# A change to a kernel

A Trainium2 kernel in raw Bass. Each change is traced through the code before it is run; then its result is given, and at the end why.

## The inputs

From the reference program:

~~~python
D_MODEL = 1024
BATCH = 1
SEQ = 512
DEPTH = 2
MEM_LEN = 256
D_FF = ((8 * D_MODEL // 3 + 255) // 256) * 256
D_MIX = D_MODEL
W_A = 3 * D_MIX // 8
W_B = 3 * D_MIX // 8
W_C = D_MIX - W_A - W_B
RG_BLOCK = 64
RG_HEADS = W_A // RG_BLOCK
RG_CONV_K = 4
RG_C = 8.0
GLA_HEADS = 4
GLA_DV = W_B // GLA_HEADS
GLA_DK = GLA_DV // 2
GLA_RANK = 16
GLA_TAU = 16.0
GLA_CHUNK = 64
CONV_K = 31
CONV_GROUPS = 4
XA_HEADS = 4
XA_HEAD_DIM = D_MODEL // XA_HEADS
ALPHA = (2.0 * DEPTH) ** 0.25
BETA = (8.0 * DEPTH) ** -0.25
EPS = 1e-5
SPLIT_SIZES = (W_A, W_A, GLA_HEADS * GLA_DK, GLA_HEADS * GLA_DK, W_B, W_B, GLA_RANK, 2 * W_C)
N_IN_COLS = 2 * W_A + 2 * GLA_HEADS * GLA_DK + 2 * W_B + GLA_RANK + 2 * W_C
kernel_name = "hybrid_rglru_gla_conformer_deepnorm"
~~~

The reference program's inputs, by name, type and shape:

~~~text
x: float32 [1, 512, 1024]
mem: float32 [1, 256, 1024]
ffn1_w_in: float32 [2, 1024, 5632]
ffn1_w_out: float32 [2, 2816, 1024]
ln1_g: float32 [2, 1024]
ln1_b: float32 [2, 1024]
mix_w_in: float32 [2, 1024, 2448]
rg_conv_w: float32 [2, 4, 384]
rg_conv_b: float32 [2, 384]
rg_w_r: float32 [2, 6, 64, 64]
rg_b_r: float32 [2, 384]
rg_w_i: float32 [2, 6, 64, 64]
rg_b_i: float32 [2, 384]
rg_lambda: float32 [2, 384]
gla_w_gate: float32 [2, 16, 192]
gla_b_gate: float32 [2, 192]
gla_norm_g: float32 [2, 96]
cv_dw_w: float32 [2, 31, 256]
cv_dw_b: float32 [2, 256]
cv_gn_g: float32 [2, 256]
cv_gn_b: float32 [2, 256]
mix_w_out: float32 [2, 1024, 1024]
ln2_g: float32 [2, 1024]
ln2_b: float32 [2, 1024]
xa_w_q: float32 [2, 1024, 1024]
xa_w_kv: float32 [2, 1024, 2048]
xa_w_o: float32 [2, 1024, 1024]
ln3_g: float32 [2, 1024]
ln3_b: float32 [2, 1024]
ffn2_w_in: float32 [2, 1024, 5632]
ffn2_w_out: float32 [2, 2816, 1024]
ln4_g: float32 [2, 1024]
ln4_b: float32 [2, 1024]
~~~

## The kernel

This version passes the check below. Parts that the changes do not touch are left out, as marked.

~~~python
import concourse.bass as bass
from concourse import mybir
from contextlib import ExitStack
F32 = mybir.dt.float32
F32R = mybir.dt.float32r
U32 = mybir.dt.uint32
ALU = mybir.AluOpType
ACT = mybir.ActivationFunctionType
AX = mybir.AxisListType
LAYERS = 2
SEQ = 512
D = 1024
MEM = 256
D_FF = 2816
P = 128
KT = D // P
FT = D_FF // P
TT = SEQ // P
ALPHA = (2.0 * LAYERS) ** 0.25
EPS = 1e-5
W_A, W_B, W_C = 384, 384, 256
AT, CT = W_A // P, W_C // P
RG_K, CONV_K = 4, 31
HEADS, DK, DV, RANK, CHUNK = 4, 48, 96, 16, 64
NCHUNK = SEQ // CHUNK
LR_ROW = DV
DVT = 3
MIXK = AT + HEADS + CT
# ... lines 29 to 47 stand in the diff
    return (layer * SLOTS + s) % SPLIT
HALF = SEQ // 2
HALVES = (slice(0, HALF), slice(HALF, SEQ))
# ... lines 51 to 68 left out
def raw_part(layer, n, k, h=0):
# ... lines 70 to 79 left out
def out_bank(layer, f, m, h=0):
    if norm_of(layer, f):
        return 1 if h else 2 + m % 2
    return 3 if h else m % 2
def x_count(layer, n, k, h=0):
# ... lines 85 to 102 left out
MIX_STEPS = [("xa", 0, 0, None), ("xa", 1, 1, None), ("xa", 2, 0, None),
             ("cg", 0, 1, None), ("ca", 0, 2, None), ("k", 0, 0, ("xa", 2)),
             ("k", 1, 1, ("cg", 0)), ("q", 0, 0, ("k", 0)), ("q", 1, 1, ("k", 1)),
# ... lines 106 to 118 stand in the diff
        return 3
    return HEADS if s - S_MIX in [MIX_SLOT["g", j] for j in range(DVT)] else 1
def raw_count(n):
    return 16 * sum(pieces(i % SLOTS) for i in range(n % RAW, n + 1, RAW))
# ... lines 123 to 126 left out
EV = {e: n + 1 for n, e in enumerate(EVAC)}
MIX_ORDER = [("r", 0), ("r", 1), ("r", 2), ("h", 0), ("h", 1), ("h", 2), ("h", 3),
             ("c", 0), ("c", 1)]
MIXED = [("r", 0), ("r", 1), ("r", 2), ("h", 0), ("h", 1), ("h", 2), ("c", 0), ("c", 1)]
# ... lines 131 to 133 left out
U_SPACE = 1088
SHIFT = U_SPACE + KT * MEM - 6 * SEQ
U_BANK = (6, 7, 4, 5)
def hybrid_decoder(nc, x_in, mem_in, consts_in, vecs_in, mats_in, w_in1, w_out1, w_in2, w_out2,
                   w_mix, w_v, w_mixout, w_kv, w_q, w_o, out):
    ctx = ExitStack()
    with ctx:
        def sb(name, shape, dt=F32):
            return ctx.enter_context(nc.sbuf_tensor(name, shape, dt))
        def sem(name):
            return ctx.enter_context(nc.semaphore(name))
# ... lines 145 to 147 left out
        raw = sb("raw", [P, RAW, UNITS * P])
        w_hi = sb("w_hi", [P, SPLIT, UNITS * P], F32R)
        w_lo = sb("w_lo", [P, SPLIT, UNITS * P], F32R)
        work = sb("work", [P, 4, SEQ])
# ... lines 152 to 160 left out
        with ExitStack() as part:
            h_hi = part.enter_context(nc.sbuf_tensor("h_hi", [P, FT, SEQ], F32R))
            h_lo = part.enter_context(nc.sbuf_tensor("h_lo", [P, FT, SEQ], F32R))
        with ExitStack() as part:
            tmp = part.enter_context(nc.sbuf_tensor("tmp", [P, 2 * FT * SEQ], F32))
        def overlay(name, at, shape):
            with ExitStack() as part:
                part.enter_context(nc.sbuf_tensor("before_" + name, [P, at], F32))
                return part.enter_context(nc.sbuf_tensor(name, shape, F32R))
# ... lines 170 to 185 left out
        region_end = ctx.enter_context(nc.sbuf_tensor("region", [P, 2 * FT * SEQ], F32))
        psum = ctx.enter_context(nc.psum_tensor("psum", [P, 8, SEQ], F32))
        act_hi, act_lo = acts_hi[:, :, 0:SEQ], acts_lo[:, :, 0:SEQ]
        RAW_Z = {0: (acts_hi, acts_lo), 2: (z2_hi, z2_lo), 3: (acts_hi, acts_lo)}
        NORMED = {0: (x0_hi, x0_lo), 1: (act_hi, act_lo), 2: (act_hi, act_lo), 3: (x3_hi, x3_lo)}
# ... lines 191 to 197 left out
        def bank(b, rows=P, cols=SEQ):
            return psum[0:rows, b, 0:cols]
        zsum, zsqsum = work[:, 0, :], work[:, 1, :]
        def zsq(m):
            return work[:, 2 + m % 2, :]
# ... lines 203 to 219 left out
        mem_raw = tmp[:, U_SPACE:U_SPACE + KT * MEM].rearrange("p (k m) -> p k m", k=KT)
# ... lines 221 to 248 left out
        def mixed_tile(k):
            kind, i = MIXED[k]
            return {"r": XC, "c": CC, "h": OO}[kind][i]
        consts_loaded = sem("consts_loaded")
        x_loaded = [sem(f"x_loaded{part}") for part in range(4)]
        vectors_loaded, mem_loaded = sem("vectors_loaded"), sem("mem_loaded")
        raw_loaded = [sem(f"raw_loaded{j}") for j in range(RAW)]
        w_hi_made = sem("w_hi_made")
        slot_split = sem("slot_split")
        slot_multiplied = sem("slot_multiplied")
# ... lines 259 to 261 left out
        gate_silu = sem("gate_silu")
        h_made = sem("h_made")
        h_split = sem("h_split")
# ... lines 265 to 270 left out
        half_done = sem("half_done")
# ... lines 272 to 284 left out
        rg_scanned = sem("rg_scanned")
# ... lines 286 to 317 left out
        def _(sp):
            def begin(layer, s):
                n = layer * SLOTS + s
                if n >= RAW:
                    sp.wait_ge(slot_split, n - RAW + 1)
                return raw[:, n % RAW, 0:slot_width(s)], raw_loaded[n % RAW]
            def rows(dram, n):
                return dram[bass.ds(n, 1)].rearrange("a p n -> (a p) n")
            def by_tile(t):
                return t.rearrange("p (k c) -> p k c", c=P)
            def load(dram, layer, s, i, per_layer):
                to, loaded = begin(layer, s)
                sp.dma_start(to, rows(dram, layer * per_layer + i)).then_inc(loaded, 16)
# ... lines 331 to 336 stand in the diff
                to, loaded = begin(layer, s)
                to, key, low = by_tile(to), by_tile(mix_tile(layer, "k", 0)), by_tile(
                    mix_tile(layer, "g", 0))
                sp.dma_start(to[:, :, 0:DK], key[:, :, 0:DK]).then_inc(loaded, 16)
                sp.dma_start(to[:, :, CHUNK:P], key[:, :, CHUNK:P]).then_inc(loaded, 16)
                sp.dma_start(to[:, :, DK:CHUNK],
                             low[:, :, LR_ROW:LR_ROW + RANK]).then_inc(loaded, 16)
            def head_gates(layer, s, j):
                to, loaded = begin(layer, s)
                for h in range(HEADS):
                    sp.dma_start(by_tile(to)[:, :, h * 32:(h + 1) * 32],
                                 by_tile(mix_tile(layer, "g", h))[:, :, j * 32:(j + 1) * 32]
                                 ).then_inc(loaded, 16)
            def mixed_weights(layer, s, m):
                to, loaded = begin(layer, s)
                src = rows(w_mixout, layer * KT + m)
                sp.dma_start(to[:, 0:AT * P], src[:, 0:AT * P]).then_inc(loaded, 16)
                for h in range(HEADS):
                    sp.dma_start(by_tile(to[h * 32:(h + 1) * 32, AT * P:(AT + DVT) * P]),
                                 src[0:DV, (AT + h) * P:(AT + h + 1) * P].rearrange(
                                     "(j i) c -> i j c", j=DVT)).then_inc(loaded, 16)
                sp.dma_start(to[:, (AT + DVT) * P:MIXT * P],
# ... lines 359 to 373 stand in the diff
                        head_gates(layer, S_MIX + s, i)
                    else:
                        load(w_mix, layer, S_MIX + s, MIX_AT[kind, i], len(MIX_TILES))
                stage(w_kv, layer, S_K, 8, 16)
                for m in range(KT):
                    mixed_weights(layer, S_MIXOUT + m, m)
                stage(w_kv, layer, S_V, 8, 16, 8)
# ... lines 381 to 387 stand in the diff
                    sp.dma_start(out[:, k:k + 2, HALVES[h]],
                                 x[:, k:k + 2, HALVES[h]]).then_inc(out_stored, 16)
            sp.wait_ge(out_stored, 128)
        @block.gpsimd
        def _(pool):
            def split(layer, s):
                n = layer * SLOTS + s
                pool.wait_ge(w_hi_made, n + 1)
                width = slot_width(s)
                nc.gpsimd.tensor_tensor(w_lo[:, n % SPLIT, 0:width], raw[:, n % RAW, 0:width],
                                        w_hi[:, n % SPLIT, 0:width].bitcast(F32),
                                        ALU.subtract).then_inc(slot_split, 1)
            def split_first_x():
                for k in range(KT):
                    pool.wait_ge(x_hi_made, k + 1)
                    nc.gpsimd.tensor_tensor(act_lo[:, k, :], x[:, k, :],
                                            act_hi[:, k, :].bitcast(F32),
# ... lines 405 to 421 left out
            def slots(layer, s0, s1):
                for s in range(s0, s1):
                    split(layer, s)
            for layer in range(0, LAYERS):
# ... lines 426 to 430 left out
                slots(layer, 4 if layer else 2, S_MIX)
                after_norm(layer, S_MIX, layer, 0)
                slots(layer, S_MIX + 4, S_K + 2)
                for k in range(AT):
                    split(layer, S_K + 2 + k)
                    pool.wait_ge(mixed_hi, layer * MIXT + k + 1)
                    nc.gpsimd.tensor_tensor(act_lo[:, k, :], mixed_tile(k),
                                            act_hi[:, k, :].bitcast(F32),
                                            ALU.subtract).then_inc(mixed_split, 1)
                slots(layer, S_K + 2 + AT, S_IN[1])
                after_norm(layer, S_IN[1], layer, 2)
                slots(layer, S_IN[1] + 4, SLOTS)
        @block.tensor
        def _(pe):
# ... lines 445 to 448 left out
            def weight(r, u):
                return w_hi[:, r, u * P:(u + 1) * P], w_lo[:, r, u * P:(u + 1) * P]
            def act(k):
                return act_hi[:, k, :], act_lo[:, k, :]
            def hi_ready(layer, s):
                pe.wait_ge(w_hi_made, layer * SLOTS + s + 1)
            def slot_ready(layer, s):
                pe.wait_ge(slot_split, layer * SLOTS + s + 1)
            def tile_of(layer, s, o, operand, n, start=True, stop=True, hi_arrived=None,
                        lo_arrived=None):
                r = ring(layer, s)
                hi_ready(layer, s)
                for k in range(n):
                    hi = weight(r, k)[0]
                    b_hi, b_lo = operand(k)
                    if hi_arrived:
                        hi_arrived(k)
                    nc.tensor.matmul(o, hi, b_hi, start=start and k == 0, stop=False)
                    if lo_arrived:
                        lo_arrived(k)
                    nc.tensor.matmul(o, hi, b_lo, start=False, stop=False)
                slot_ready(layer, s)
                for k in range(n):
                    last = nc.tensor.matmul(o, weight(r, k)[1], operand(k)[0],
                                            start=False, stop=stop and k == n - 1)
                last.then_inc(slot_multiplied, 1)
            def tokens_of(layer, s, n, outs, a_hi, a_lo, width, k0, summed=None):
                r = ring(layer, s)
                hi_ready(layer, s)
                for u in range(n):
                    for t, o in enumerate(outs):
                        for a in (a_hi, a_lo):
                            nc.tensor.matmul(o, a[:, k0 + u, t * P:(t + 1) * P],
                                             w_hi[:, r, u * width:(u + 1) * width],
                                             start=k0 + u == 0 and a is a_hi, stop=False)
                slot_ready(layer, s)
                for t, o in enumerate(outs):
                    for u in range(n):
                        last = nc.tensor.matmul(o, a_hi[:, k0 + u, t * P:(t + 1) * P],
                                                w_lo[:, r, u * width:(u + 1) * width],
                                                start=False, stop=k0 + u == KT - 1)
                    if summed and t < len(outs) - 1:
                        last.then_inc(summed, 1)
                last.then_inc(slot_multiplied, 1)
            def first_pair(layer, s, n, hi_arrived, lo_arrived, act=act):
                slot_ready(layer, s)
                slot_ready(layer, s + 1)
                for k in range(n):
# ... lines 497 to 503 left out
                    for j in range(2):
                        last = nc.tensor.matmul(bank(j), weight(ring(layer, s + j), k)[0], b_lo,
                                                start=False, stop=k == n - 1)
                        if k == n - 1:
                            last.then_inc(slot_multiplied, 1)
# ... lines 509 to 514 left out
            def raw_pair(layer, s, x_layer, n):
                z_hi, z_lo = RAW_Z[n]
                def half(j, h, between=None):
# ... lines 518 to 532 left out
                slot_ready(layer, s)
                half(0, 0, lambda: stats_rest(x_layer, n, 1))
                half(0, 1).then_inc(slot_multiplied, 1)
                slot_ready(layer, s + 1)
                half(1, 0)
                half(1, 1).then_inc(slot_multiplied, 1)
            def second_pair(layer, s, outs, x_layer, n):
                x_hi, x_lo = NORMED[n]
                def hi_by_hi(h):
                    cols = HALVES[h]
                    for k in range(KT):
                        pe.wait_ge(x_hi_made, x_count(x_layer, n, k // 2 * 2 + 1, h))
                        nc.tensor.matmul(outs[0][:, cols], weight(ring(layer, s), k)[0],
                                         x_hi[:, k, cols], start=h == 0 and k == 0, stop=False)
                def lo_by_hi(h):
                    cols = HALVES[h]
                    for k in range(KT):
                        nc.tensor.matmul(outs[0][:, cols], weight(ring(layer, s), k)[1],
                                         x_hi[:, k, cols], start=False, stop=False)
                def hi_by_lo(h):
                    cols = HALVES[h]
                    for k in range(KT):
                        pe.wait_ge(x_split, x_count(x_layer, n, k // 2 * 2 + 1, h))
                        last = nc.tensor.matmul(outs[0][:, cols], weight(ring(layer, s), k)[0],
# ... lines 557 to 559 left out
                hi_ready(layer, s)
                pe.wait_ge(raw_sums_read, 2 * raw_norm(x_layer, n) + 1)
                for h in range(2):
                    hi_by_hi(h)
                    if h == 0:
                        hi_by_lo(0)
                        slot_ready(layer, s)
                    lo_by_hi(h)
                hi_by_lo(1).then_inc(slot_multiplied, 1)
                tile_of(layer, s + 1, outs[1], lambda k: (x_hi[:, k, :], x_lo[:, k, :]), KT)
            def column_means(o, sources, cols, start, stop):
                for source in sources:
                    last = nc.tensor.matmul(o, average, source[:, cols],
                                            start=start and source is sources[0],
                                            stop=stop and source is sources[-1])
# ... lines 575 to 591 left out
            def ffn(layer, f, n):
                base = layer * (2 * FT) + f * FT
                def pair(i):
                    s = S_IN[f] + 2 * i
                    outs = [bank(hidden_bank(layer, f, i, g)) for g in range(2)]
                    if raw and i == 1:
                        second_pair(layer, s, outs, *raw)
                        return
                    if raw and i == 2:
                        pe.wait_ge(raw_sums_read, 2 * raw_norm(*raw) + 2)
                    elif i >= 2:
                        pe.wait_ge(gate_silu, base + i - 1)
                        pe.wait_ge(h_made, base + i - 1)
                    if raw and not f and i == 3:
                        pe.wait_ge(x_returned, 2 * layer)
                    operand = normed if raw and not f and i == 2 else act
                    for g in range(2):
                        tile_of(layer, s + g, outs[g], operand, KT)
                def normed(k):
                    return x3_hi[:, k, :], x3_lo[:, k, :]
                raw = norm_of(layer, f)
                if raw:
                    raw_pair(layer, S_IN[f], *raw)
                else:
                    first_pair(layer, S_IN[f], KT, *first_x())
# ... lines 617 to 664 stand in the diff
                for m in range(m0, m1):
                    if m >= 2:
                        pe.wait_ge(z_added, z_count(layer, n, m - 2))
                    tile_of(layer, s0 + m, bank(m % 2), act, units)
            def mixer(layer):
                E = layer * EVACS
                def project(kind, i):
                    free = BANK_FREE[kind, i]
                    if free:
                        pe.wait_ge(evac, E + EV[free])
                    if (kind, i) == ("ca", 0):
                        pe.wait_ge(raw_sums_read, 2 * raw_norm(layer, 0) + 2)
                    if (kind, i) == ("ca", 1):
                        pe.wait_ge(xc_ready, layer * AT + AT)
                    if (kind, i) == ("k", 0):
                        pe.wait_ge(x_returned, 2 * layer + 1)
                    tile_of(layer, S_MIX + MIX_SLOT[kind, i], bank(MIX_BANK[kind, i]),
                            normed if (kind, i) == ("ca", 0) else act, KT)
# ... lines 683 to 697 left out
                            bank(6 + g), mats[0:CHUNK, (2 * AT + g) * P:][:, 0:P],
                            KK[0][0:CHUNK, :], start=True, stop=True)
                    last.then_inc(gla_gate_ready, 1)
# ... lines 701 to 710 stand in the diff
                    for t in range(TT):
                        for g in range(2):
                            last = nc.tensor.transpose(
# ... lines 714 to 778 left out
                def memory_key(m):
# ... lines 780 to 785 left out
                    tile_of(layer, S_K + m, bank((m + 1) % 2, P, MEM),
                            lambda k: (mem_hi[:, k, :], mem_lo[:, k, :]), KT)
                raw_pair(layer, S_MIX, layer, 0)
                second_pair(layer, S_MIX + 2, [bank(0), bank(1)], layer, 0)
# ... lines 790 to 836 left out
            def attention(layer):
# ... lines 838 to 912 left out
                first_pair(layer, S_AO, KT, context_arrived,
                           lambda k: pe.wait_ge(ctx_split, layer * KT + k + 1), ctx_operand)
                out_rest(layer, S_AO, 2, KT, ctx_operand, 2, KT - 2)
                def half_hi(m, o, cols):
                    for k in range(KT):
                        w = weight(ring(layer, S_AO + m), k)[0]
                        nc.tensor.matmul(o, w, q_hi[:, k, cols], start=k == 0, stop=False)
                        nc.tensor.matmul(o, w, q_lo[:, k, cols], start=False, stop=False)
                def half_lo(m, o, cols):
                    for k in range(KT):
                        last = nc.tensor.matmul(o, weight(ring(layer, S_AO + m), k)[1],
# ... lines 924 to 927 left out
                for m in range(KT - 2, KT):
                    pe.wait_ge(z_added, z_count(layer, 2, m - 2))
                    hi_ready(layer, S_AO + m)
                    half_hi(m, psum[:, m % 2, a], a)
                    slot_ready(layer, S_AO + m)
                    half_lo(m, psum[:, m % 2, a], a).then_inc(half_done, 1)
# ... lines 934 to 936 left out
                half_lo(KT - 2, psum[:, 2, b], b).then_inc(slot_multiplied, 1)
                stats_first(layer, 2, 1)
                half_hi(KT - 1, psum[:, 3, b], b)
                half_lo(KT - 1, psum[:, 3, b], b).then_inc(slot_multiplied, 1)
# ... lines 941 to 946 left out
        def _(act):
            A = nc.scalar.activation
            def vec(c, rows=P):
                return vecs[0:rows, c:c + 1]
            for part in range(4):
                act.dma_start(x[:, 2 * part:2 * part + 2, :],
                              x_in[:, 2 * part:2 * part + 2, :]).then_inc(x_loaded[part], 16)
            act.dma_start(consts[:, :], consts_in).then_inc(consts_loaded, 16)
# ... lines 955 to 967 stand in the diff
            w_hi_of(1)
# ... lines 969 to 974 stand in the diff
                if m == 0:
                    A(z_hi[:, :, SEQ:ROW],
                      vecs[:, c:c + 2 * KT].rearrange("p (w k) -> p k w", w=2), ACT.Copy)
# ... lines 978 to 999 left out
            def scaled(layer, n, k):
                affine(layer, n, k, slice(0, SEQ))
                act.drain()
                A(act_hi[:, k, :], x[:, k, :], ACT.Copy).then_inc(x_hi_made, 1)
            def scaled_pair(layer, n, h, k):
# ... lines 1005 to 1010 left out
                act.drain()
                A(act_hi[:, k:k + 2, cols], x[:, k:k + 2, cols], ACT.Copy).then_inc(x_hi_made, 2)
# ... lines 1013 to 1029 stand in the diff
                def affines(h, k):
                    affine(layer, n, k, HALVES[h])
                    affine(layer, n, k + 1, HALVES[h])
                def copied(h, k):
                    cols = HALVES[h]
                    A(hi[:, k:k + 2, cols], x[:, k:k + 2, cols], ACT.Copy).then_inc(x_hi_made, 2)
                def sums_of(j):
                    act.wait_ge(slot_multiplied, next_s + j + 1)
                    o = to(j)
                    A(sums[:, 2 * j:2 * j + 2], psum[:, 2 * j + 1, HALF:HALF + 2], ACT.Copy)
                    A(o[:, HALVES[0]], psum[:, 2 * j, HALVES[0]], ACT.Copy)
                    A(o[:, HALVES[1]], psum[:, 2 * j + 1, HALVES[0]],
# ... lines 1042 to 1052 stand in the diff
                copied(0, 0)
                copied(0, 2)
                square_of_mean(layer, n, 1)
                affines(0, 4)
                root(layer, n, 1)
                affines(0, 6)
                act.drain()
                copied(0, 4)
                copied(0, 6)
                for k in range(0, KT, 2):
                    affines(1, k)
                    act.drain()
# ... lines 1065 to 1071 stand in the diff
                silu_table()
            def returned(n, parts):
                for part in parts:
                    back, k = (act_hi, act_lo)[part // 4], part % 4 * 2
                    last = A(back[:, k:k + 2, :], NORMED[n][part // 4][:, k:k + 2, :], ACT.Copy)
                return last
            def ffn(layer, f, n):
                base = layer * (2 * FT) + f * FT
                s0 = layer * SLOTS + S_IN[f]
                raw = norm_of(layer, f)
                for i in range(FT):
                    if raw and i == 0:
                        act.wait_ge(raw_normed, raw_norm(*raw) + 1)
                        A(work[:, 0, :], work[:, 0, :], ACT.Silu,
                          bias=sums[:, 1:2]).then_inc(gate_silu, 1)
                        continue
                    w_hi_of(s0 + 2 * i + SPLIT)
                    if i >= 2:
                        act.wait_ge(h_made, base + i - 1)
                    if raw and not f and i == 1:
                        act.wait_ge(x_split, x_count(*raw, KT - 1, 1))
                        returned(3, range(0, 4))
                    A(work[:, i % 2, :], bank(hidden_bank(layer, f, i, 0)),
                      ACT.Silu).then_inc(gate_silu, 1)
                    w_hi_of(s0 + 2 * i + 1 + SPLIT)
                    if raw and not f and i == 1:
                        returned(3, range(4, 8)).then_inc(x_returned, 1)
                    if f == 0 and i in (4, 5):
                        decay_rates(layer, i - 4)
# ... lines 1101 to 1114 stand in the diff
                def square_b():
# ... lines 1116 to 1124 stand in the diff
                def l(n):
                    return lam[:, n * AT:(n + 1) * AT]
                if part == 0:
# ... lines 1128 to 1137 left out
            def mixer(layer):
                def read(kind, i):
                    step(layer, S_MIX + MIX_SLOT[kind, i])
                    return bank(MIX_BANK[kind, i])
                def l(n):
                    return lam[:, n * AT:(n + 1) * AT]
                def rg_sigmoids(t):
                    for g, (dst, c) in enumerate(((RR, V_BR), (II, V_BI))):
# ... lines 1146 to 1170 left out
                def memory_key(m):
                    step(layer, S_K + m)
                    A(k_st[:, m, :], bank((m + 1) % 2, P, MEM), ACT.Copy).then_inc(kv_read, 1)
                def hi(k):
                    kind, i = MIXED[k]
                    if kind == "r":
                        act.wait_ge(rg_mixed, layer * AT + i + 1)
                    if kind == "h":
                        act.wait_ge(head_mixed, layer * DVT + i + 1)
                    A(act_hi[:, k, :], mixed_tile(k), ACT.Copy).then_inc(mixed_hi, 1)
                act.wait_ge(x_split, x_count(layer, 0, KT - 1, 1))
                returned(0, range(0, 4))
                A(xa_pad[:, 2, RG_K - 1:], read("xa", 2), ACT.Copy).then_inc(evac, 1)
                returned(0, range(4, 6))
                A(CC[0], read("cg", 0), ACT.Sigmoid).then_inc(evac, 1)
                returned(0, range(6, 8)).then_inc(x_returned, 1)
                step(layer, S_MIX + MIX_SLOT["ca", 0])
                rg_sigmoids(0)
                rg_sigmoids(1)
                A(KK[0], read("k", 0), ACT.Copy).then_inc(evac, 1)
# ... lines 1191 to 1197 left out
                A(KK[1], read("k", 1), ACT.Copy).then_inc(evac, 1)
# ... lines 1199 to 1208 left out
                A(QQ[0], read("q", 0), ACT.Copy).then_inc(evac, 1)
                for t in range(AT):
                    A(RR[t], TH[t], ACT.Sqrt).then_inc(rg_factors, 1)
                for g in range(2):
                    act.wait_ge(gla_cum, layer * 2 + g + 1)
                    A(EB[g], bank(6 + g), ACT.Exp, scale=1 / 16)
                    A(KI[g], bank(6 + g), ACT.Exp, scale=-1 / 16)
                    if g:
                        A(QQ[1], read("q", 1), ACT.Copy).then_inc(evac, 1)
# ... lines 1218 to 1228 stand in the diff
                A(GG[1], read("g", 1), ACT.Silu).then_inc(evac, 1)
                act.wait_ge(gla_qk, layer * 2 + 2)
                A(GG[2], read("g", 2), ACT.Silu).then_inc(evac, 1)
                act.wait_ge(score_ready, layer * 2 + 2)
                act.wait_ge(mem_loaded, layer * 16 + 16)
                A(mem_hi, mem_raw, ACT.Copy).then_inc(mem_hi_made, 1)
                act.wait_ge(rg_scanned, layer * AT + AT)
# ... lines 1236 to 1265 left out
                for m in range(KT):
                    step(layer, S_MIXOUT + m)
                    square(layer, 1, m, m, slice(0, SEQ))
            def attention(layer):
                step(layer, S_V)
                step(layer, S_V + 1)
                square_of_mean(layer, 1, 0)
                root(layer, 1, 0)
                for k in range(KT):
                    if k in (0, 1, 3, 5):
                        step(layer, S_V + 2 + (k + 1) // 2)
                    scaled(layer, 1, k)
                    if k == 4:
                        for m in range(2):
                            A(v_st[:, m, 0:SEQ], bank(V_BANK[0] + m), ACT.Copy).then_inc(kv_read, 1)
                step(layer, S_V + 6)
                act.wait_ge(v_summed, layer * 2 + 2)
                A(v_st[:, 0, SEQ:], bank(V_BANK[1]), ACT.Copy).then_inc(kv_read, 1)
                step(layer, S_V + 7)
                A(v_st[:, 1, SEQ:], bank(V_BANK[1] + 1), ACT.Copy).then_inc(kv_read, 1)
                act.wait_ge(kv_split, layer * 2 + 2)
                def q_tile(m):
                    step(layer, S_Q + m)
                    A(q_hi[:, m, :], bank(m % 2), ACT.Copy).then_inc(q_hi_made, 1)
# ... lines 1290 to 1300 left out
                def turned(h):
# ... lines 1302 to 1304 left out
                    A(pT_hi[:, :, :], psum[:, 4:6, :], ACT.Copy).then_inc(pT_hi_made, 1)
                def context(h):
                    for e in range(2):
                        act.wait_ge(ctx_ready, layer * KT + 2 * h + e + 1)
                        A(q_hi[:, 2 * h + e, :], bank(6 + e), ACT.Copy).then_inc(ctx_hi_made, 1)
# ... lines 1310 to 1331 left out
                def square_b():
# ... lines 1333 to 1358 left out
        def _(dve):
# ... lines 1360 to 1371 left out
            def done(layer, s):
                dve.wait_ge(slot_multiplied, layer * SLOTS + s + 1)
# ... lines 1374 to 1384 left out
            def residual(layer, n, s0, per_tile, alpha, between=None, at=lambda m: m % 2):
                dve.drain()
                V.memset(work[:, 0:2, :], 0.0)
                if later(layer, n):
                    dve.wait_ge(vectors_loaded, (layer + 1) * VECTOR_LOADS * 16)
                for m in range(WHOLE[n]):
                    if between and m in between:
                        between[m]()
                    done(layer, s0 + (m + 1) * per_tile - 1)
                    V.scalar_tensor_tensor(x[:, m, :], x[:, m, :], alpha, bank(at(m)), ALU.mult,
                                           ALU.add).then_inc(z_added, 1)
                    if m == KT - 1:
                        return
                    dve.drain()
                    V.tensor_tensor(zsum, zsum, x[:, m, :], ALU.add)
                    dve.wait_ge(z_squared, z_count(layer, n, m))
                    V.tensor_tensor(zsqsum, zsqsum, zsq(m), ALU.add).then_inc(z_summed, 1)
                    if later(layer, n):
                        raw_lo(layer, n, m, 0, slice(0, SEQ))
# ... lines 1404 to 1462 left out
            def normed_sums(layer, n, j, to):
                dve.wait_ge(raw_sums_read, 2 * raw_norm(layer, n) + j + 1)
                t = to.rearrange("p (h s) -> p h s", h=2)
# ... lines 1466 to 1472 left out
            def ffn(layer, f, n):
                base = layer * (2 * FT) + f * FT
                raw = norm_of(layer, f)
                if raw:
                    normed_sums(*raw, 0, work[:, 0, :]).then_inc(raw_normed, 1)
                    normed_sums(*raw, 1, work[:, 3, :])
                    dve.drain()
                for i in range(FT):
                    h, hi, lo = work[:, 2 + i % 2, :], h_hi[:, i, :], h_lo[:, i, :]
                    done(layer, S_IN[f] + 2 * i + 1)
                    dve.wait_ge(gate_silu, base + i + 1)
                    if raw and i == 0:
                        V.scalar_tensor_tensor(h, work[:, 3, :], sums[:, 3:4], work[:, 0, :],
                                               ALU.add, ALU.mult).then_inc(h_made, 1)
                    else:
                        V.tensor_tensor(h, work[:, i % 2, :], bank(hidden_bank(layer, f, i, 1)),
                                        ALU.mult).then_inc(h_made, 1)
                    dve.drain()
                    V.tensor_copy(hi, h)
                    dve.drain()
# ... lines 1493 to 1504 stand in the diff
                def l(n):
                    return lam[:, n * AT:(n + 1) * AT]
# ... lines 1507 to 1529 left out
            def mixer(layer):
# ... lines 1531 to 1546 left out
                def gated_input(t):
                    done(layer, S_MIX + MIX_SLOT["ca", t])
# ... lines 1549 to 1564 left out
                def scanned(t):
# ... lines 1566 to 1573 left out
                    V.tensor_tensor_scan(XC[t], TH[t], RR[t], 0.0, ALU.mult,
                                         ALU.add).then_inc(rg_scanned, 1)
# ... lines 1576 to 1650 left out
                for t in range(2):
                    to = xa_pad[:, t, RG_K - 1:]
# ... lines 1653 to 1703 left out
            def attention(layer):
# ... lines 1705 to 1758 left out
                for m in range(KT - 2, KT):
                    dve.wait_ge(half_done, layer * HALF_TILES + HALF_BASE[2] + m - KT + 3)
# ... lines 1761 to 1771 left out
def kernel(**inputs):
# ... lines 1773 to 1776 left out
    L = LAYERS
# ... lines 1778 to 1804 left out
    w_v = np.ascontiguousarray(v.reshape(L, 2, 4, P, W_B).transpose(0, 1, 3, 2, 4)).reshape(
# ... lines 1806 to 1808 left out
    for n, (kind, i) in enumerate(MIX_ORDER):
        rows, at = {"r": (P, i * P), "h": (DV, W_A + i * DV), "c": (P, W_A + W_B + i * P)}[kind]
# ... lines 1811 to 1867 left out
~~~

## The check

Each version is built for the chip and then run in the instruction-level simulator with its race detector on. The run must end, and the outputs must be finite and agree with the reference within bounds. A version can fail by a data race, a semaphore race, a deadlock, NaN or inf, wrong values, a read of memory that it has not written, or a refusal by the build. The simulator fills memory that was never written with NaN and refuses most reads of bytes that still belong to an earlier tile.

## Change 1, to the kernel above

~~~diff
--- before.py
+++ after.py
@@ -29,19 +29,28 @@
 MIXT = AT + DVT + CT
 XH, XD = 4, 256
 XSCALE = XD ** -0.5
-UNITS = 12
-RAW, SPLIT = 4, 2
-S_IN = (0, 119)
-S_OUT = (44, 163)
-S_MIX, S_K, S_MIXOUT, S_V, S_Q, S_AO = 60, 79, 87, 95, 103, 111
-SLOTS = 179
-V_SLOT = 11
-MIX_SLOTS, MEM_SLOT = 19, 16
+UNITS = 8
+RAW, SPLIT = 4, 4
+OUT_UNITS = (0, 8, 15, 22)
+OUT_SLOTS = len(OUT_UNITS) - 1
+V_SLOT, V_SLOTS = 11, 4
+MIX_SLOTS = 17 + V_SLOTS
+S_IN = (0, 44 + KT * OUT_SLOTS + MIX_SLOTS + 40)
+S_OUT = (S_IN[0] + 44, S_IN[1] + 44)
+S_MIX = S_OUT[0] + KT * OUT_SLOTS
+S_K = S_MIX + MIX_SLOTS
+S_MIXOUT, S_V, S_Q, S_AO = S_K + 8, S_K + 16, S_K + 24, S_K + 32
+SLOTS = S_OUT[1] + KT * OUT_SLOTS
+def out_part(s):
+    if S_OUT[0] <= s < S_MIX:
+        return (s - S_OUT[0]) % OUT_SLOTS
+    return (s - S_OUT[1]) % OUT_SLOTS if s >= S_OUT[1] else None
 def slot_width(s):
-    if S_OUT[0] <= s < S_MIX or s >= S_OUT[1]:
-        return FT // 2 * P
-    if S_MIX + V_SLOT <= s < S_MIX + V_SLOT + 2:
-        return 4 * W_B
+    r = out_part(s)
+    if r is not None:
+        return (OUT_UNITS[r + 1] - OUT_UNITS[r]) * P
+    if S_MIX + V_SLOT <= s < S_MIX + V_SLOT + V_SLOTS:
+        return KT // V_SLOTS * W_B
     return KT * P
 TOTAL = LAYERS * SLOTS
 def ring(layer, s):
@@ -106,13 +115,15 @@
              ("cg", 1, 0, ("q", 0)), ("ca", 1, 3, None), ("g", 0, 1, ("q", 1)),
              ("g", 1, 0, ("cg", 1)), ("g", 2, 1, ("g", 0)), ("ya", 0, 0, ("g", 1)),
              ("ya", 1, 1, ("g", 2)), ("ya", 2, 0, ("ya", 0))]
-MIX_SLOT = {(k, i): n if n < V_SLOT else n + 2 for n, (k, i, _, _) in enumerate(MIX_STEPS)}
+MIX_SLOT = {(k, i): n if n < V_SLOT else n + V_SLOTS for n, (k, i, _, _) in enumerate(MIX_STEPS)}
 MIX_BANK = {(k, i): b for k, i, b, _ in MIX_STEPS}
 BANK_FREE = {(k, i): w for k, i, _, w in MIX_STEPS}
 MIX_TILES = [(k, i, None, None) for k, n in (("xa", 3), ("ya", 3), ("k", 2), ("q", 2), ("g", 4),
                                              ("ca", 2), ("cg", 2)) for i in range(n)]
 MIX_AT = {(k, i): n for n, (k, i, _, _) in enumerate(MIX_TILES)}
 def pieces(s):
+    if out_part(s) == 1:
+        return 2
     if S_MIXOUT <= s < S_V:
         return 2 + HEADS
     if s - S_MIX == MIX_SLOT["k", 0]:
@@ -331,6 +342,19 @@
             def stage(dram, layer, s0, n, per_layer=None, first=0):
                 for i in range(n):
                     load(dram, layer, s0 + i, first + i, per_layer or n)
+            def hidden_weights(dram, layer, s0):
+                half = FT // 2
+                for m in range(KT):
+                    for r in range(OUT_SLOTS):
+                        to, loaded = begin(layer, s0 + OUT_SLOTS * m + r)
+                        u0, u1 = OUT_UNITS[r:r + 2]
+                        for p in range(2):
+                            a, b = max(u0, p * half), min(u1, (p + 1) * half)
+                            if a < b:
+                                sp.dma_start(to[:, (a - u0) * P:(b - u0) * P],
+                                             rows(dram, (layer * KT + m) * 2 + p)[
+                                                 :, (a - p * half) * P:(b - p * half) * P]
+                                             ).then_inc(loaded, 16)
             def mix_tile(layer, kind, i):
                 return rows(w_mix, layer * len(MIX_TILES) + MIX_AT[kind, i])
             def first_keys(layer, s):
@@ -359,15 +383,15 @@
                              src[:, (AT + HEADS) * P:MIXK * P]).then_inc(loaded, 16)
             for layer in range(0, LAYERS):
                 stage(w_in1, layer, S_IN[0], 44)
-                stage(w_out1, layer, S_OUT[0], 16)
+                hidden_weights(w_out1, layer, S_OUT[0])
                 for s in range(MIX_SLOTS):
-                    if V_SLOT <= s < V_SLOT + 2:
-                        load(w_v, layer, S_MIX + s, s - V_SLOT, 2)
+                    if V_SLOT <= s < V_SLOT + V_SLOTS:
+                        to, loaded = begin(layer, S_MIX + s)
+                        v, width = s - V_SLOT, slot_width(S_MIX + s)
+                        sp.dma_start(to, rows(w_v, layer * 2 + v // 2)[
+                            :, v % 2 * width:(v % 2 + 1) * width]).then_inc(loaded, 16)
                         continue
-                    if s == MEM_SLOT:
-                        sp.wait_ge(rg_scanned, layer * AT + AT)
-                        sp.dma_start(mem_raw, mem_in).then_inc(mem_loaded, 16)
-                    kind, i = MIX_STEPS[s if s < V_SLOT else s - 2][0:2]
+                    kind, i = MIX_STEPS[s if s < V_SLOT else s - V_SLOTS][0:2]
                     if (kind, i) == ("k", 0):
                         first_keys(layer, S_MIX + s)
                     elif kind == "g":
@@ -381,7 +405,7 @@
                 stage(w_q, layer, S_Q, 8)
                 stage(w_o, layer, S_AO, 8)
                 stage(w_in2, layer, S_IN[1], 44)
-                stage(w_out2, layer, S_OUT[1], 16)
+                hidden_weights(w_out2, layer, S_OUT[1])
             for h in range(2):
                 for k in range(0, KT, 2):
                     sp.wait_ge(x_finished, h * KT + k + 2)
@@ -617,48 +641,52 @@
                 for i in range(1, FT):
                     pair(i)
                 def hidden(r):
-                    return lambda u: (h_hi[:, FT // 2 * r + u, :], h_lo[:, FT // 2 * r + u, :])
+                    return lambda u: (h_hi[:, OUT_UNITS[r] + u, :], h_lo[:, OUT_UNITS[r] + u, :])
                 for m in range(KT - 1):
+                    if m == 0:
+                        pe.wait_ge(gate_silu, base + FT - 1)
+                        pe.wait_ge(h_made, base + FT - 1)
                     if m >= 2:
                         pe.wait_ge(z_added, z_count(layer, n, m - 2))
-                    for r in range(2):
-                        pe.wait_ge(h_split, base + (r + 1) * FT // 2)
-                        tile_of(layer, S_OUT[f] + 2 * m + r, bank(out_bank(layer, f, m)),
-                                hidden(r), FT // 2,
-                                r == 0, r == 1)
-                def hi_passes(r, u0, u1, o, cols):
-                    for u in range(u0, u1):
-                        w, v = weight(ring(layer, s + r), u)[0], FT // 2 * r + u
+                    for r in range(OUT_SLOTS):
+                        pe.wait_ge(h_split, base + OUT_UNITS[r + 1])
+                        tile_of(layer, S_OUT[f] + OUT_SLOTS * m + r, bank(out_bank(layer, f, m)),
+                                hidden(r), OUT_UNITS[r + 1] - OUT_UNITS[r],
+                                r == 0, r == OUT_SLOTS - 1)
+                def units(r):
+                    return OUT_UNITS[r + 1] - OUT_UNITS[r]
+                def hi_passes(r, o, cols):
+                    for u in range(units(r)):
+                        w, v = weight(ring(layer, s + r), u)[0], OUT_UNITS[r] + u
                         nc.tensor.matmul(o, w, h_hi[:, v, cols], start=v == 0, stop=False)
                         nc.tensor.matmul(o, w, h_lo[:, v, cols], start=False, stop=False)
                 def lo_passes(r, o, cols):
-                    for u in range(FT // 2):
-                        v = FT // 2 * r + u
+                    for u in range(units(r)):
+                        v = OUT_UNITS[r] + u
                         last = nc.tensor.matmul(o, weight(ring(layer, s + r), u)[1], h_hi[:, v, cols],
                                                 start=False, stop=v == FT - 1)
                     return last
                 m = KT - 1
-                s = S_OUT[f] + 2 * m
+                s = S_OUT[f] + OUT_SLOTS * m
                 a, b = HALVES
                 pe.wait_ge(z_added, z_count(layer, n, m - 2))
                 o = psum[:, out_bank(layer, f, m), a]
-                hi_ready(layer, s)
-                hi_passes(0, 0, FT // 2, o, a)
-                slot_ready(layer, s)
-                lo_passes(0, o, a)
-                hi_ready(layer, s + 1)
-                hi_passes(1, 0, FT // 2, o, a)
-                slot_ready(layer, s + 1)
-                lo_passes(1, o, a).then_inc(half_done, 1)
+                for r in range(OUT_SLOTS):
+                    hi_ready(layer, s + r)
+                    hi_passes(r, o, a)
+                    slot_ready(layer, s + r)
+                    last = lo_passes(r, o, a)
+                last.then_inc(half_done, 1)
                 o = psum[:, out_bank(layer, f, m, 1), b]
-                hi_passes(0, 0, 4, o, b)
+                hi_passes(0, o, b)
+                lo_passes(0, o, b).then_inc(slot_multiplied, 1)
                 stats_first(layer, n, 0)
                 stats_rest(layer, n, 0)
-                hi_passes(0, 4, FT // 2, o, b)
-                lo_passes(0, o, b).then_inc(slot_multiplied, 1)
-                hi_passes(1, 0, FT // 2, o, b)
+                hi_passes(1, o, b)
+                lo_passes(1, o, b).then_inc(slot_multiplied, 1)
+                hi_passes(2, o, b)
                 stats_first(layer, n, 1)
-                lo_passes(1, o, b).then_inc(slot_multiplied, 1)
+                lo_passes(2, o, b).then_inc(slot_multiplied, 1)
                 if layer == LAYERS - 1 and f == 1:
                     stats_rest(layer, n, 1)
             def out_rest(layer, s0, n, units, act, m0, m1):
@@ -701,10 +729,10 @@
                 def values():
                     pe.wait_ge(rg_gate_read, layer * 6 + 6)
                     pe.wait_ge(gla_exp, layer * 2 + 2)
-                    for s in range(2):
-                        tokens_of(layer, S_MIX + V_SLOT + s, 4,
+                    for s in range(V_SLOTS):
+                        tokens_of(layer, S_MIX + V_SLOT + s, KT // V_SLOTS,
                                   [bank(4 + t, P, W_B) for t in range(TT)],
-                                  act_hi, act_lo, W_B, s * 4)
+                                  act_hi, act_lo, W_B, s * (KT // V_SLOTS))
                 def turned_keys():
                     pe.wait_ge(evac, E + EV["v", 3])
                     pe.wait_ge(gla_qk, layer * 2 + 2)
@@ -955,13 +983,14 @@
             act.wait_ge(eps_set, 1)
             A(small[:, 46:47], small[:, 47:48], ACT.Silu)
             def w_hi_of(n):
+                if n >= TOTAL:
+                    return
                 if n >= SPLIT:
                     act.wait_ge(slot_multiplied, n - SPLIT + 1)
-                if n < TOTAL:
-                    act.wait_ge(raw_loaded[n % RAW], raw_count(n))
-                    width = slot_width(n % SLOTS)
-                    A(w_hi[:, n % SPLIT, 0:width], raw[:, n % RAW, 0:width],
-                      ACT.Copy).then_inc(w_hi_made, 1)
+                act.wait_ge(raw_loaded[n % RAW], raw_count(n))
+                width = slot_width(n % SLOTS)
+                A(w_hi[:, n % SPLIT, 0:width], raw[:, n % RAW, 0:width],
+                  ACT.Copy).then_inc(w_hi_made, 1)
             def step(layer, s):
                 w_hi_of(layer * SLOTS + s + SPLIT)
             w_hi_of(0)
@@ -969,6 +998,8 @@
             for k in range(KT):
                 act.wait_ge(x_loaded[k // 2], 16)
                 A(act_hi[:, k, :], x[:, k, :], ACT.Copy).then_inc(x_hi_made, 1)
+            w_hi_of(2)
+            w_hi_of(3)
             def raw_hi(layer, n, m, cols):
                 c = V_LN + 16 * n
                 z_hi = RAW_Z[n][0]
@@ -1013,17 +1044,19 @@
             def scaled_by_halves(layer, n, next_s, square_b):
                 square_of_mean(layer, n, 0)
                 root(layer, n, 0)
-                w_hi_of(next_s)
+                if n != 2:
+                    w_hi_of(next_s + 1)
                 scaled_pair(layer, n, 0, 0)
                 scaled_pair(layer, n, 0, 2)
                 square_b()
-                w_hi_of(next_s + 1)
+                w_hi_of(next_s + 2)
                 square_of_mean(layer, n, 1)
                 scaled_pair(layer, n, 0, 4)
                 root(layer, n, 1)
                 scaled_pair(layer, n, 0, 6)
                 for k in range(0, KT, 2):
                     scaled_pair(layer, n, 1, k)
+                w_hi_of(next_s + 3)
                 silu_table()
             def scaled_later(layer, n, next_s, square_b, to):
                 hi = NORMED[n][0]
@@ -1042,11 +1075,12 @@
                       ACT.Copy).then_inc(raw_sums_read, 1)
                 square_of_mean(layer, n, 0)
                 root(layer, n, 0)
-                w_hi_of(next_s)
+                if n != 2:
+                    w_hi_of(next_s + 1)
                 affines(0, 0)
                 affines(0, 2)
                 square_b()
-                w_hi_of(next_s + 1)
+                w_hi_of(next_s + 2)
                 if n != 2:
                     act.wait_ge(slot_multiplied, next_s)
                 act.drain()
@@ -1065,7 +1099,6 @@
                     copied(1, k)
                     if k == 0:
                         sums_of(0)
-                        w_hi_of(next_s + 2)
                     if k == 4:
                         w_hi_of(next_s + 3)
                 sums_of(1)
@@ -1101,14 +1134,14 @@
                 root_table()
                 s0 = layer * SLOTS + S_OUT[f]
                 for m in range(KT - 1):
-                    for r in range(2):
-                        w_hi_of(s0 + 2 * m + r + SPLIT)
+                    for r in range(OUT_SLOTS):
+                        w_hi_of(s0 + OUT_SLOTS * m + r + SPLIT)
                     square(layer, n, m, m, slice(0, SEQ))
                     if later(layer, n):
                         raw_hi(layer, n, m, slice(0, SEQ))
                 square(layer, n, KT - 1, KT - 1, HALVES[0])
                 if not later(layer, n):
-                    scaled_by_halves(layer, n, s0 + 16,
+                    scaled_by_halves(layer, n, s0 + KT * OUT_SLOTS,
                                      lambda: square(layer, n, KT - 1, KT, HALVES[1]))
                     return
                 raw_hi(layer, n, KT - 1, HALVES[0])
@@ -1116,9 +1149,9 @@
                     square(layer, n, KT - 1, KT, HALVES[1])
                     raw_hi(layer, n, KT - 1, HALVES[1])
                 if f:
-                    scaled_later(layer, n, s0 + 16, square_b, lambda j: work[:, 3 * j, :])
+                    scaled_later(layer, n, s0 + KT * OUT_SLOTS, square_b, lambda j: work[:, 3 * j, :])
                 else:
-                    scaled_later(layer, n, s0 + 16, square_b,
+                    scaled_later(layer, n, s0 + KT * OUT_SLOTS, square_b,
                                  lambda j: xa_pad[:, j, RG_K - 1:])
             def decay_rates(layer, part):
                 lm = vecs[:, V_LAM:V_LAM + AT]
@@ -1218,11 +1251,13 @@
                     A(GP[g], GP[g], ACT.Exp, scale=1 / 16).then_inc(gla_exp, 1)
                 A(CC[1], read("cg", 1), ACT.Sigmoid).then_inc(evac, 1)
                 step(layer, S_MIX + MIX_SLOT["ca", 1])
-                for s in range(2):
+                for s in range(V_SLOTS):
                     step(layer, S_MIX + V_SLOT + s)
                 for t in range(TT):
                     A(v_tok[:, t, :], bank(4 + t, P, W_B), ACT.Copy).then_inc(evac, 1)
                 A(GG[0], read("g", 0), ACT.Silu).then_inc(evac, 1)
+                act.wait_ge(rg_scanned, layer * AT + AT)
+                act.dma_start(mem_raw, mem_in).then_inc(mem_loaded, 16)
                 act.wait_ge(ktok_ready, layer + 1)
                 A(k_tok[:, :, :].rearrange("p t e -> p (t e)"),
                   psum[:, 6:8, :].rearrange("p b s -> p (b s)"), ACT.Copy).then_inc(ktok_read, 1)
@@ -1493,12 +1528,12 @@
                     V.tensor_tensor(lo, h, hi.bitcast(F32), ALU.subtract).then_inc(h_split, 1)
                     if f == 0 and i == 5:
                         decay_rates(layer)
-                residual(layer, n, S_OUT[f], 2, 2 * ALPHA, at=lambda m: out_bank(layer, f, m))
+                residual(layer, n, S_OUT[f], OUT_SLOTS, 2 * ALPHA, at=lambda m: out_bank(layer, f, m))
                 m = KT - 1
                 dve.wait_ge(half_done, layer * HALF_TILES + HALF_BASE[n] + 1)
                 half_added(m, out_bank(layer, f, m), HALVES[0], 2 * ALPHA)
                 def added_b():
-                    done(layer, S_OUT[f] + 2 * KT - 1)
+                    done(layer, S_OUT[f] + OUT_SLOTS * KT - 1)
                     half_added(m, out_bank(layer, f, m, 1), HALVES[1], 2 * ALPHA)
                 norm_by_halves(layer, n, 4 * EPS, added_b)
             def decay_rates(layer):
~~~

### Trace

1. The hunks in order.
- Constants: UNITS 12 to 8, SPLIT 2 to 4. Each output tile takes three slots (8, 7, 7 units) and the values take four.
- MIX_SLOT and `pieces` follow: part 1 arrives in two DMAs.
- SP: `hidden_weights` is added, `w_v` is cut in halves, and the memory load is removed.
- PE: three parts per output tile, last-tile halves reordered, `values` over four slots.
- ACT: `w_hi_of` returns early at TOTAL; `w_hi_of(2)` and `(3)` are added at start; calls in both `scaled_*` functions are renumbered; three steps per tile; the memory DMA is issued from ACT.
- DVE: `per_tile` is OUT_SLOTS.

2. Widths. The parts are 1024, 896 and 896 columns, and a value slot is 2*384 = 768. All fit UNITS*P = 1024. Space: raw falls from 24576 to 16384 bytes... that is per four slots: 4*1536*4 = 24576 before and 4*1024*4 = 16384 after. Each w_hi/w_lo goes from 2*1536*4 = 12288 to 4*1024*4 = 16384. The sum is 49152 before and after, so nothing grows.

3. Numbering. S_IN[0]=0, S_OUT[0]=44, S_MIX=44+24=68, MIX_SLOTS=21, S_K=89, S_MIXOUT=97, S_V=105, S_Q=113, S_AO=121, S_IN[1]=44+24+21+40=129. S_AO+8 = 129 agrees. SLOTS=129+44+24=197.

4. Part 1 covers units 8 to 15 with half = 11. p=0 gives 8..11 into columns 0..3 units, and p=1 gives 11..15 into 3..7. That is two DMAs, matching `pieces` = 2. Part 0 lies wholly in p=0 and part 2 wholly in p=1, one DMA each. `raw_count` stays right.

5. Do the value rows match? v//2 picks the old row and v%2 picks 768 of its 1536 columns, two k units. `tokens_of` uses k0 = 0, 2, 4, 6 with n=2, and stop comes at k0+u==7. Closed by those numbers.

6. Last output tile, PE: `hi_passes(0, o, b)`, then `lo_passes(0, o, b).then_inc(slot_multiplied, 1)`, comes before `stats_first`. ACT calls `w_hi_of(next_s + 1)`, which waits `slot_multiplied` >= next_s-2, that is slot s0+21. The increment no longer sits behind the statistics, so that wait is met.

7. The `w_hi_of` sequence must name every slot once and in order, because `w_hi_made` is a count. First trips: 0, 1, 2, 3; then ffn i=0 gives 4 and 5, and i=21 gives 46 and 47. The out loop gives `s0 + OUT_SLOTS * m + r + SPLIT`: m=0 gives 48..50, m=6 gives 66..68. With next_s = 68, the count made is 69.

8. `scaled_later` for n=0, whose lines are all printed: `w_hi_of(next_s + 1)` = 69, `w_hi_of(next_s + 2)` = 70, and at k==4 `w_hi_of(next_s + 3)` = 71. `sums_of` makes no such call. Count: 72.

9. The ACT mixer is printed from its first instruction. Its first `step` is in `read("xa", 2)`: slot 68+2, so `w_hi_of(68 + 2 + 4)` = `w_hi_of(74)`. Are 72 and 73 made anywhere? With SPLIT 2 the same call gave next_s+4, directly after next_s+3. With SPLIT 4 it gives next_s+6. No printed line between supplies 72 or 73, and the path is contiguous. Two slots are skipped.

10. First consequence. `w_hi_of(74)` waits `slot_multiplied` >= 71, then `raw_loaded[74 % 4 = 2]`. It writes w_hi[2] and raises `w_hi_made` to 73. Pool's `split(layer, 72)` waits exactly for 73, then reads raw[0] and w_hi[0]. w_hi[0] still holds slot 68's high part. raw[0] is filled by SP's DMA for slot 72, whose completion goes only to `raw_loaded[0]`.

11. Has anyone on that chain waited for it? Pool has no wait on `raw_loaded` in `split`; it relied on ACT's wait inside `w_hi_of(72)`, which never runs. ACT waited on `raw_loaded[2]`, a later DMA of the same issuing engine. The Trainium skill's DMA page says completion is not FIFO per issuing engine and that only the full semaphore count shows data landed. So the DMA write of raw[0] and Pool's read may be unordered. The same doubt holds for raw[1] for slot 73, which takes three DMAs.

12. Does the run reach that point? SP's load of 74 needs `slot_split` >= 71, and 72 can be reached from count 72. PE slots 68..70 need `w_hi_made` up to 71. Both hold, so Pool gets its false release in layer 0's mixer.

13. Further on, n=2: attention's ending steps are partly left out. `scaled_later` skips next_s+1 and makes +2 and +3. The ffn has `if raw and i == 0: ... continue`, then i=1 calls `w_hi_of(s0 + 2 + 4)`, so +4 and +5 are missing again. If attention reached next_s+1, the count is 129+4-2 = 131. PE's `second_pair` on slot 131 needs 132, while ACT's next call waits `slot_multiplied` >= 132, the product of slot 131. Each waits on the other: a hang, but later than step 10.

14. Memory load moved to ACT: `act.wait_ge(rg_scanned, ...)` stands before the DMA and `mem_loaded` is waited before `mem_raw` is read. The waits on the bytes it overwrites are partly in lines left out, so this stays open and does not decide. Initial `w_hi_of(2)` and `(3)` need no product, and their raw loads need no split since n < RAW.

15. Ranking. The skipped slots 72 and 73 come first: Pool may read raw[0] with no order against its load in layer 0's mixer. The hang of step 13 follows in layer 0's second ffn. The earliest fault would be the unordered access, so a data race is forecast. The hang is the main alternative if the detector takes one queue's DMAs as ordered.

Verdict before the run: it fails with a data race (chance of passing: 3 in 100).

### Result

The version deadlocked.

~~~text
DeadlockException: Deadlock detected!
simulate(): machine quiescent with 6 timeline(s) still parked — deadlock:
  Core 0: PE waits for ACT, ACT waits for PE.
  Core 0: PE is stuck at I-6196 (EventSemaphore, just before kernel.py:569): w_hi_made (Sem111) is 131 and must be >= 132. ACT I-15334 (Activation, kernel.py:992) would add 1, but comes 1 instruction after I-15333, where ACT is stuck; 252 more instructions would add to it.
  Core 0: ACT is stuck at I-15333 (EventSemaphore, just before kernel.py:992): slot_multiplied (Sem113) is 131 and must be >= 132. PE I-6276 (Matmult, kernel.py:580) would add 1, but comes 48 instructions after I-6196, where PE is stuck; 262 more instructions would add to it.
  Core 0: DVE is stuck at I-17799 (EventSemaphore, just before kernel.py:1523): slot_multiplied (Sem113) is 131 and must be >= 133. PE I-6276 (Matmult, kernel.py:580) would add 1, but comes 48 instructions after I-6196, where PE is stuck; 262 more instructions would add to it.
  Core 0: PL is stuck at I-1298 (TensorTensor, kernel.py:421): w_hi_made (Sem111) is 131 and must be >= 132. ACT I-15334 (Activation, kernel.py:992) would add 1, but comes 1 instruction after I-15333, where ACT is stuck; 252 more instructions would add to it.
  Core 0: SP is stuck at I-378 (DMACopy, kernel.py:341): slot_split (Sem112) is 131 and must be >= 132. PL I-1298 (TensorTensor, kernel.py:421) would add 1, but PL is stuck at it; 262 more instructions would add to it.
~~~

## Why change 1 failed

Another version passed the same check. Against the failing version:

~~~diff
--- before.py
+++ after.py
@@ -1117,6 +1117,8 @@
                         act.wait_ge(raw_normed, raw_norm(*raw) + 1)
                         A(work[:, 0, :], work[:, 0, :], ACT.Silu,
                           bias=sums[:, 1:2]).then_inc(gate_silu, 1)
+                        for r in range(2):
+                            w_hi_of(s0 + r + SPLIT)
                         continue
                     w_hi_of(s0 + 2 * i + SPLIT)
                     if i >= 2:
@@ -1212,6 +1214,8 @@
                         act.wait_ge(head_mixed, layer * DVT + i + 1)
                     A(act_hi[:, k, :], mixed_tile(k), ACT.Copy).then_inc(mixed_hi, 1)
                 act.wait_ge(x_split, x_count(layer, 0, KT - 1, 1))
+                for s in range(2):
+                    step(layer, S_MIX + s)
                 returned(0, range(0, 4))
                 A(xa_pad[:, 2, RG_K - 1:], read("xa", 2), ACT.Copy).then_inc(evac, 1)
                 returned(0, range(4, 6))
~~~

ACT must make the high part of every slot once, because `w_hi_made` is a bare count. With `SPLIT` at 4, two places jump two slots. `scaled_later` ends at `w_hi_of(next_s + 3)`, slot 71 in the first mixer, and `read("xa", 2)` then calls `w_hi_of(74)`. In the second ffn, `continue` at i=0 skips the calls for 133 and 134, and i=1 calls `w_hi_of(135)`.

At that call slots 0 to 132 have been passed, less 72 and 73: 133 - 2 = 131, the printed `w_hi_made`. `w_hi_of(135)` waits for `slot_multiplied` at 132, the product of slot 131. PE, in `second_pair`, needs `w_hi_made` at 132 for that product. A shortfall d leaves the count at n - d, while the awaited product needs n - 3, so the cycle closes at d = 4.

The passing version adds `step(layer, S_MIX + s)` for 72 and 73, and `w_hi_of(s0 + r + SPLIT)` for 133 and 134. Each pair restores two counts, so either alone would break this cycle in layer 0 (not run). It would not be a cure: the place left unrepaired still jumps two slots, and stale high parts remain. Together they cure it. With `SPLIT` 2 the same calls followed on from `next_s + 3` without a gap. The deciding rule is the code's count arithmetic, which holds on every schedule, so a chip would hang too (not run).

The trace in hindsight. Step 15 went wrong. Step 13 had already derived this hang: 131 against 132, each side waiting on the other. It was put second because the read of raw[0], taken for unordered, comes earlier. That assumed the detector reports such a read, which nothing printed shows. The hang follows from counts alone, and the "if" about attention could be tested: its step to slot 130 was the only sequence without another gap, and 131 confirms it.

The message does not report a race of steps 10 and 11. The Trainium skill's DMA page denies completion order per issuing engine; one queue does not order a read or a write after an earlier write either. The passing version does not raise that question, since `w_hi_of(72)` and `w_hi_of(73)` wait on `raw_loaded[0]` and `raw_loaded[1]`. The memory load left open in step 14 is not the reported fault, and the passing version keeps it.

To carry over. When a ring's lookahead constant changes, list the slot numbers that every producer call yields across phase boundaries and special first iterations, and add up the gaps: a bare count turns a shortfall equal to the lookahead into a certain hang.
